# A change to a kernel

A Trainium2 kernel in Tile. Each change is traced through the code before it is run; then its result is given, and at the end why.

## The inputs

From the reference program:

~~~python
D_MODEL = 1024
BATCH = 1
SEQ = 256
DEPTH = 1
PLE_DIM = 256
D_FF = 2816
MLA_HEADS = 8
MLA_NOPE = 64
MLA_ROPE = 32
MLA_QK = MLA_NOPE + MLA_ROPE
MLA_V = 64
MLA_Q_RANK = 256
MLA_KV_RANK = 128
ROPE_THETA = 10000.0
DIFF_HEADS = 4
DIFF_QK = 64
DIFF_V = 2 * DIFF_QK
MIX_WIDTH = MLA_HEADS * MLA_V + DIFF_HEADS * DIFF_V
IN_SIZES = (MLA_Q_RANK, MLA_KV_RANK, MLA_ROPE,
            DIFF_HEADS * 2 * DIFF_QK, DIFF_HEADS * 2 * DIFF_QK, DIFF_HEADS * DIFF_V)
N_IN = sum(IN_SIZES)
IN_OFFSETS = [int(v) for v in np.cumsum(IN_SIZES)[:-1]]
Q_BLOCK = 128
EPS = 1e-6
DEPTH_2 = 2
N_EVEN = (DEPTH_2 + 1) // 2
N_ODD = DEPTH_2 // 2
HG_HEADS = 4
HG_DK = 128
HG_DV = 128
HG_WIDTH = HG_HEADS * HG_DK
HG_CHUNK = 32
CV_CH = D_MODEL - HG_HEADS * HG_DV
CV_K = 31
IN_COLS = 4 * HG_WIDTH + 2 * CV_CH
POOL_WINDOWS = (2, 4, 8, 16)
POOL_GROUPS = len(POOL_WINDOWS)
POOL_CH = D_MODEL // POOL_GROUPS
MEM_LEN = 256
XA_HEADS = 4
XA_DH = D_MODEL // XA_HEADS
LN_EPS = 1e-5
RMS_EPS = 1e-6
def setup_inputs(seed=0):
    out = dict(first_inputs(seed))
    for name, value in second_inputs(seed + 1).items():
        if name != "x":
            out[name + "_2"] = value
    return out
def setup_inputs(seed=0):
    import zlib
    import numpy as np
    out = dict(_drawn_inputs(seed))
    spreads = {}
    factors = {'g_ffn1': 5.415,
     'g_mix': 3.133,
     'g_q_lat': 8.0,
     'g_kv_lat': 8.0,
     'g_mla_q': 8.0,
     'g_mla_k': 8.0,
     'g_diff_q': 6.005,
     'g_diff_k': 6.309,
     'g_diff_sub': 5.774,
     'g_ffn2': 7.943,
     'g_ple_in': 8.0,
     'b_ple_gate': 8.0,
     'g_ple_out': 6.263,
     'lb_param_2': 6.795,
     'mem_ln_g_2': 8.0,
     'mem_ln_b_2': 5.492,
     'hg_norm_g_2': 8.0,
     'cv_b_2': 64.0,
     'cv_ln_g_2': 64.0,
     'cv_ln_b_2': 64.0,
     'pool_scale_2': 8.0}
    for name, (base, spread) in spreads.items():
        noise = np.random.default_rng([zlib.crc32(name.encode()), seed]).standard_normal(out[name].shape)
        drawn = base * np.exp(spread * noise) if base else spread * noise
        out[name] = __import__('jax').numpy.asarray(drawn.astype(out[name].dtype))
    for name, factor in factors.items():
        out[name] = (out[name] * factor).astype(out[name].dtype)
    return out
~~~

## The kernel

This version passes the check below. Parts that the changes do not touch are left out, as marked.

~~~python
import math
from collections import deque
import numpy as np
import concourse.bass as bass
import concourse.tile as tile
from concourse import mybir
F32 = mybir.dt.float32
F32R = mybir.dt.float32r
U32 = mybir.dt.uint32
AF = mybir.ActivationFunctionType
ALU = mybir.AluOpType
AX = mybir.AxisListType
P = 128
T = 256
D = 1024
NB = D // P
DFF = 2816
NF = DFF // P
RMS_EPS = 1e-6
LN_EPS = 1e-5
ALPHA = 4.0 ** 0.25
LAM_INIT = 0.2
LOOK_HI = 4
LOOK_LO = 3
RAW_BUFS = 3
W_BUFS = 6
HEAD = 4
F_TAPS = 1
D_MIX = (2, 3)
D_XA = 2
D_F2 = 1
D_P = 1
D_PP = 2
D_LB = 1
POOL_ADDS = (1, 4)
O_HEAD = 4
A_HEAD = 3
TAP_STEP = 2
D_F1 = 5
MEM_AT = 8
# ... lines 41 to 47 stand in the diff
LAG_R = 1
OUT_AT = (7, 8)
G_HEAD = 2
Q_HEAD = 3
P_HEAD = 0
C_HEAD = 2
E2_ACT = 0
TAIL_R = 0
TAIL_N = 0
F_MIX = (1, 1, 0)
F_DIFF = (0, 1, 1, 1)
MLA_LAG = 0
F_MLA = (0, 1, 0, 0, 1, 0, 0, 0, 0, 0, 0, 0)
F_GATE = 2
F_HY = (1, 0, 2, 2, 2, 1, 1)
F_POOL = (2, 2, 1, 1, 1, 1, 2, 1, 1)
# ... lines 64 to 70 stand in the diff
    return np.asarray(a).reshape(-1, P).T
def rows(a):
    v = np.asarray(a).reshape(1, -1)
    return np.broadcast_to(v, (P, v.shape[1]))
def column(*parts):
    return np.concatenate([np.asarray(v, np.float32).reshape(-1) for v in parts]).reshape(P, 1)
def vec_items():
    z32 = np.zeros(32, np.float32)
    one32 = np.ones(32, np.float32)
    items = [(n, (lambda i, n=n: blocks(i[n]))) for n in (
        "g_ffn1", "g_mix", "g_ffn2", "g_ple_in", "b_ple_gate", "g_ple_out", "g_q_lat", "g_kv_lat",
        "g_diff_sub", "hg_norm_g_2", "cv_b_2", "cv_ln_g_2", "cv_ln_b_2", "pool_scale_2",
        "mem_ln_g_2", "mem_ln_b_2", "ln_mix_g_2", "ln_mix_b_2", "ln_xa_g_2", "ln_xa_b_2",
        "ln_ffn_g_2", "ln_ffn_b_2", "lb_param_2")]
    items += [
        ("mla_q", lambda i: column(i["g_mla_q"][0][:64], one32, z32)),
        ("mla_k", lambda i: column(i["g_mla_k"][0][:64], one32, z32)),
        ("diff_q", lambda i: column(i["g_diff_q"], i["g_diff_q"])),
        ("diff_k", lambda i: column(i["g_diff_k"], i["g_diff_k"])),
        ("rope_q", lambda i: rows(i["g_mla_q"][0][64:])),
        ("rope_k", lambda i: rows(i["g_mla_k"][0][64:])),
        ("lam", lambda i: np.concatenate([rows(i["lambda_q1"]), rows(i["lambda_q2"]),
                                          rows(i["lambda_k1"]), rows(i["lambda_k2"])], axis=1)),
        ("cv_w", lambda i: np.asarray(i["cv_w_2"])[0, :, 0, :].reshape(31, 4, P)
            .transpose(2, 1, 0).reshape(P, 124)),
    ]
    return items
VEC_COLS = dict(g_ffn1=8, g_mix=8, g_ffn2=8, g_ple_in=8, b_ple_gate=8, g_ple_out=8, g_q_lat=2,
                g_kv_lat=1, g_diff_sub=1, hg_norm_g_2=4, cv_b_2=4, cv_ln_g_2=4, cv_ln_b_2=4,
                pool_scale_2=8, mem_ln_g_2=8, mem_ln_b_2=8, ln_mix_g_2=16, ln_mix_b_2=16,
                ln_xa_g_2=16, ln_xa_b_2=16, ln_ffn_g_2=16, ln_ffn_b_2=16, lb_param_2=12,
                mla_q=1, mla_k=1, diff_q=1, diff_k=1, rope_q=32, rope_k=32, lam=256, cv_w=124)
VEC_AT = {}
_n = 0
for _k, _v in VEC_COLS.items():
    VEC_AT[_k] = _n
    _n += _v
NVEC = _n
def shape_constants():
    ident = np.eye(P, dtype=np.float32)
    i = np.arange(P)
    same = (i[:, None] // 32) == (i[None, :] // 32)
    low = (same & (i[:, None] <= i[None, :])).astype(np.float32)
    up = (same & (i[:, None] > i[None, :])).astype(np.float32)
    inv = 10000.0 ** (-np.arange(0, 32, 2, dtype=np.float64) / 32)
    ang = (np.arange(T, dtype=np.float32)[:, None] * inv.astype(np.float32)[None, :])
    cos = np.cos(ang).astype(np.float32)
    sin = np.sin(ang).astype(np.float32)
    cs = np.concatenate([cos, cos, -sin, sin], axis=1).reshape(2, P, 64).transpose(1, 0, 2)
    pos = np.arange(1, 17, dtype=np.float64)
    cnt = np.concatenate([np.maximum(w / pos, 1.0) for w in (2, 4, 8, 16)]).astype(np.float32)
    const = np.concatenate([ident, low, up, cs.reshape(P, 128), np.broadcast_to(cnt, (P, 64))],
                           axis=1).astype(np.float32)
    q = np.arange(T)
    dist = np.abs(q[:, None] - q[None, :]).astype(np.float32)
    dist = dist.reshape(2, P, T).transpose(1, 0, 2).reshape(P, 2 * T)
    bias = np.stack([-(2.0 ** (-8.0 * (h + 1) / 4)) * dist for h in range(4)])
    return const, np.ascontiguousarray(bias, np.float32)
C_ID, C_LOW, C_UP, C_CS, C_CNT, NCONST = 0, 128, 256, 384, 512, 576
def act_blocks(a):
    a = np.asarray(a).reshape(T, -1)
    return np.ascontiguousarray(a.T.reshape(-1, P, T).transpose(1, 0, 2).reshape(P, -1))
class Null:
    def __getattr__(self, name):
        return self
    def __call__(self, *a, **k):
        return self
    def __getitem__(self, k):
        return self
    def __enter__(self):
        return self
    def __exit__(self, *a):
        return False
NULL = Null()
class Net:
    def __init__(self, tc=None, aps=None, order=None, dbg=None):
        self.dry = tc is None
        self.order = [] if self.dry else order
        self.packers = {}
        self.pos = 0
        self.prepped = 0
        self.rested = 0
        self.delayed = []
        self.eager = False
        self.half = {}
        self.loaded = 0
        self.ready = {}
        self.raws = {}
        self.bg = deque()
# ... lines 160 to 166 stand in the diff
            self.pe, self.ve, self.ac, self.po = (
                tc.nc.tensor, tc.nc.vector, tc.nc.scalar, tc.nc.gpsimd)
            self.chunks = chunks_of(order)
            self.chunk_of = {}
            for c, (units, _, _) in enumerate(self.chunks):
                for u in units:
                    self.chunk_of[u] = c
    def Tt(self, name, dt=F32, w=512):
        return NULL if self.dry else self.pT.tile([P, w], dt, name=name, tag="T", bufs=T_BUFS)
    def St(self, name, w=T):
        return NULL if self.dry else self.pS.tile([P, w], F32, name=name, tag="S", bufs=S_BUFS)
    def st(self, name, w):
        return NULL if self.dry else self.pst.tile([P, w], F32, name=name, tag="st%d" % w, bufs=ST_BUFS[w])
    def ps(self, name):
        return NULL if self.dry else self.pps.tile([P, 512], F32, name=name, tag="ps", bufs=8)
    def vec(self, name, c=0, n=1):
        a = VEC_AT[name] + c
        return self.vt[:, a:a + n]
    def get(self, name, u, width, whole=False):
        self.background(1)
        if self.dry:
            self.order.append((name, u, width, whole))
            return NULL, NULL
        p = self.pos
        assert self.order[p] == (name, u, width, whole), (self.order[p], name, u)
        while self.prepped < min(p + 1 + LOOK_HI, len(self.order)):
            self.prep_hi(self.prepped)
            self.prepped += 1
        while self.rested < min(p + 1 + LOOK_LO, len(self.order)):
            self.prep_lo(self.rested)
            self.rested += 1
        self.pos += 1
        self.tick()
        return self.ready.pop(p)
    def background(self, c):
        for _ in range(c):
            if self.bg:
                try:
                    next(self.bg[0])
                except StopIteration:
                    self.bg.popleft()
    def later(self, *fns):
        if self.dry or self.eager:
            for f in fns:
                f()
        else:
            self.delayed.append(list(fns))
    def tick(self):
        for fns in list(self.delayed):
            fns.pop(0)()
        self.delayed = [f for f in self.delayed if f]
# ... lines 218 to 224 stand in the diff
        units, at, width = self.chunks[c]
        if c not in self.raws:
            self.raws[c] = self.praw.tile([P, 2048], F32, name="raw", tag="raw", bufs=RAW_BUFS)
# ... lines 228 to 236 stand in the diff
        src = self.aps["wts"][at:at + P * width].rearrange("(p c) -> p c", p=P)
        self.nc.sync.dma_start(out=raw[:, :width], in_=src)
        self.raws[c] = raw
        self.loaded += 1
    def prep_hi(self, i):
        c = self.chunk_of[i]
        while self.loaded < min(c + RAW_BUFS, len(self.chunks)):
            self.load(self.loaded)
        units, _, _ = self.chunks[c]
        off = sum(self.order[j][2] for j in units if j < i)
        w = self.order[i][2]
        raw = self.raws[c][:, off:off + w]
        if self.order[i][3]:
            self.half[i] = (raw, None)
            return
        hi = self.pw.tile([P, 1024], F32R, name="hi", tag="hi", bufs=W_BUFS)
        for c in self.pieces(i, w):
            self.ac.copy(hi[:, c], raw[:, c])
        self.half[i] = (raw, hi)
    def prep_first(self):
        if not self.dry:
            self.prep_hi(self.prepped)
            self.prep_lo(self.prepped)
            self.prepped += 1
            self.rested += 1
    @staticmethod
    def pieces(i, w):
        return [slice(0, w)] if i else [slice(0, 512), slice(512, w)]
    def prep_lo(self, i):
        raw, hi = self.half.pop(i)
        w = self.order[i][2]
        if hi is None:
            self.ready[i] = (raw, None)
            return
        lo = self.pw.tile([P, 1024], F32R, name="lo", tag="lo", bufs=W_BUFS)
        for c in self.pieces(i, w):
            self.ve.tensor_tensor(lo[:, c], raw[:, c], hi[:, c].bitcast(F32), ALU.subtract)
        self.ready[i] = (hi, lo)
    def flush_bg(self):
        while self.bg:
            for _ in self.bg.popleft():
                self.tick()
        self.settle()
    def mm(self, out, a, b, start=True, stop=True, **k):
        self.pe.matmul(out, a, b, start=start, stop=stop, **k)
    def stream_T(self, *a, **k):
        for _ in self.gen_T(*a, **k):
            pass
    def stream_B(self, *a, **k):
        for _ in self.gen_B(*a, **k):
            pass
    def gen_T(self, name, tiles, src, x, evac, w=T, whole=(), xf=None):
        left = {}
        for j, k in tiles:
            left[j] = left.get(j, 0) + 1
        seen = set()
        self.packers[name] = lambda inp, u: np.concatenate(
            [src(inp, j, k) for j, k in tiles[8 * u:8 * u + 8]], axis=1)
        acc = {}
        for t, (j, k) in enumerate(tiles):
            if t % 8 == 0:
                hi, lo = self.get(name, t // 8, P * min(8, len(tiles) - t), t // 8 in whole)
            if j not in acc:
# ... lines 300 to 315 left out
            if t % 8 == 7 or t + 1 == len(tiles):
                yield
    def gen_B(self, name, K, N, kper, src, x, evac, step=None):
        self.packers[name] = lambda inp, u: np.concatenate(
            [src(inp, u * kper + i) for i in range(kper)], axis=1)
        acc = [self.ps("accB"), self.ps("accB")]
        for u in range(K // kper):
            hi, lo = self.get(name, u, kper * N)
            for i in range(kper):
                k = u * kper + i
                xk = x(k) if callable(x) else x[k]
                for t in range(2):
                    o = acc[t][:, :N]
                    xh = xk[:, t * P:(t + 1) * P]
                    xl = xk[:, T + t * P:T + (t + 1) * P]
                    c = slice(i * N, (i + 1) * N)
                    self.mm(o, xh, hi[:, c], start=(k == 0), stop=False)
                    self.mm(o, xl, hi[:, c], start=False, stop=False)
                    self.mm(o, xh, lo[:, c], start=False, stop=(k == K - 1))
            if step is not None:
                step(u)
            if u + 1 < K // kper:
                yield
        for t in range(2):
            evac(t, acc[t][:, :N])
        yield
    def split(self, src, gain=None, name="xs"):
        xs = self.Tt(name, F32R)
        self.split_into(xs, src, gain)
        return xs
    def split_all(self, src, ks, name):
        out, pend = {}, None
        for k in ks:
            v = src(k)
            xs = out[k] = self.Tt(name, F32R)
            hi = xs[:, :T]
            self.ac.copy(hi, v)
            if pend is not None:
                self.ve.tensor_tensor(*pend, ALU.subtract)
            pend = (xs[:, T:], v, hi.bitcast(F32))
        self.ve.tensor_tensor(*pend, ALU.subtract)
        return out
    def split_later(self, src, name="xs"):
        xs = self.Tt(name, F32R)
        hi = xs[:, :T]
        self.later(lambda: self.ac.copy(hi, src),
                   lambda: self.ve.tensor_tensor(xs[:, T:], src, hi.bitcast(F32), ALU.subtract))
        return xs
    def split_into(self, xs, src, gain=None):
        hi = xs[:, :T]
        if gain is None:
            self.ac.copy(hi, src)
            self.ve.tensor_tensor(xs[:, T:], src, hi.bitcast(F32), ALU.subtract)
        else:
            self.ac.activation(hi, src, AF.Copy, scale=gain)
            self.ve.scalar_tensor_tensor(xs[:, T:], src, gain, hi.bitcast(F32), ALU.mult, ALU.subtract)
    def setup(self):
        nc, po = self.nc, self.po
        if self.dry:
            self.v0 = self.vt = self.ct = self.ident = self.low = self.up = NULL
            self.ones = self.mhalf = self.ropes = self.lam = NULL
            self.mone = NULL
            return
# ... lines 379 to 385 stand in the diff
        self.ones = c.tile([P, P], F32, name="ones")
        self.mhalf = c.tile([P, 8], F32, name="mhalf")
        self.mone = c.tile([P, 2], F32, name="mone")
        po.memset(self.ones, 1.0)
        po.memset(self.mhalf, -0.5)
        po.memset(self.mone, -1.0)
        warm = self.ps("warm")
        for i in range(WARM):
            self.mm(warm[:, :P], self.ones, self.ones, start=(i == 0), stop=(i + 1 == WARM))
# ... lines 395 to 401 stand in the diff
        dg = self.Tt("dg")
        self.ve.tensor_tensor(
            dg[:, :T].rearrange("p (a b) -> p a b", a=2) if not self.dry else NULL,
            self.ident.unsqueeze(1).to_broadcast([P, 2, P]),
            cols.unsqueeze(2).to_broadcast([P, 2, P]), ALU.mult)
        return dg[:, :T]
    def bcast(self, out, dg):
        self.mm(out, self.ones, dg)
    def debug(self, name, tiles, w=T):
        if self.dbg is not None and not self.dry:
            self.dbg(self, name, tiles, w)
class Stats:
    def __init__(self, net, n, eps, sums, tail=1):
        self.net, self.n, self.eps, self.sums, self.tail = net, n, eps, sums, tail
        self.acc = [None, None]
        self.last = [[], []]
        self.k = 0
        self.z = {}
    def add(self, z):
        self.accumulate(z, self.square(z))
    def square(self, z):
        sq = self.net.St("sq")
        self.net.ac.activation(sq, z, AF.Square)
        return sq
    def accumulate(self, z, sq):
        net = self.net
        self.z[self.k] = z
        for i, v in enumerate((sq, z) if self.sums else (sq,)):
            if self.k == 0:
                self.acc[i] = v
            elif self.k < self.n - self.tail:
                if self.k == 1:
                    a = net.St("acc%d" % i)
                    net.ve.tensor_tensor(a, self.acc[i], v, ALU.add)
                    self.acc[i] = a
                else:
                    net.ve.tensor_tensor(self.acc[i], self.acc[i], v, ALU.add)
            else:
                self.last[i].append(v)
        self.k += 1
    def totals(self):
        net = self.net
        tot = net.ps("tot")
        one = net.ones[:, 0:1]
        for c in range(1 + self.tail):
            for i in ((1, 0) if self.sums else (0,)):
                v = self.last[i][c - 1] if c else self.acc[i]
                for t in range(2):
                    net.mm(tot[:, 2 * i + t:2 * i + t + 1], v[:, t * P:(t + 1) * P], one,
                           start=(c == 0 and t == 0 and i == int(self.sums)), stop=(c == self.tail),
                           skip_group_check=True)
        return tot
    def rms(self):
        net = self.net
        tot = self.totals()
        ms = net.st("ms", 2)
        r = net.st("r", 2)
        net.ve.tensor_scalar(ms, tot[:, 0:2], 1.0 / (self.n * P), self.eps, ALU.mult, ALU.add)
        net.po.tensor_tensor(r, ms, net.mhalf[:, :2], ALU.pow)
        return r
    def rms_rows(self, dg, *scales):
        net = self.net
        pb = net.ps("pb")
# ... lines 465 to 524 left out
class Norm:
    W = T + 2
    def __init__(self, net, name, off=0, delay=1, over=1.0):
        self.delay = delay
        self.net, self.g, self.b, self.off = net, name + "_g_2", name + "_b_2", off
        self.stats = Stats(net, NB, LN_EPS / over ** 2, True, TAIL_N)
        self.pend = None
        self.xs, self.keep = {}, {}
    def add(self, k, z):
        n, ve, ac, po = self.net, self.net.ve, self.net.ac, self.net.po
        W = self.W
        g, b = n.vec(self.g, self.off + k), n.vec(self.b, self.off + k)
        xs = self.xs[k] = n.Tt("xs", F32R, 2 * W)
        for i, v in enumerate((g, b)):
            c = T + i
            po.tensor_copy(xs[:, c:c + 1], v)
            po.tensor_tensor(xs[:, W + c:W + c + 1], v, xs[:, c:c + 1].bitcast(F32), ALU.subtract)
        ac.activation(xs[:, :T], z, AF.Copy, scale=g)
        sq = self.stats.square(z)
        def rest():
            ve.scalar_tensor_tensor(xs[:, W:W + T], z, g, xs[:, :T].bitcast(F32), ALU.mult, ALU.subtract)
            self.stats.accumulate(z, sq)
        if self.pend is not None:
            self.pend()
        self.pend = rest
        if k == NB - 1:
            rest()
            self.rows = Rows(n, self.stats, None, self.delay)
    def apply(self, o, name, copy):
        n, ve = self.net, self.net.ve
        R, NM = self.rows.rb
        t = n.St(name)
        c = n.st("c", 2)
        copy(c, o[:, T:T + 2])
        ve.tensor_tensor(t, o[:, :T], R, ALU.mult)
        ve.scalar_tensor_tensor(t, NM, c[:, 0:1], t, ALU.mult, ALU.add)
        return t, c[:, 1:2]
    def values(self, pace=1):
        n, ve, ac = self.net, self.net.ve, self.net.ac
        for k in range(NB):
            while not self.rows.ready:
                yield
            R, NM = self.rows.rb
            x = n.St("x")
            z = self.stats.z[k]
            ve.tensor_tensor(x, z, R, ALU.mult)
            ve.tensor_tensor(x, x, NM, ALU.add)
            g, b = n.vec(self.g, self.off + k), n.vec(self.b, self.off + k)
            n.later(lambda x=x, g=g, b=b: ac.activation(x, x, AF.Identity, scale=g, bias=b))
            self.keep[k] = x
            for _ in range(pace):
                yield
def w2(inp, name, l=0):
    return inp[name][l]
def cut(w, k, j):
    return w[k * P:(k + 1) * P, j * P:(j + 1) * P]
def row_tiles(nj, K, head=0, korder=None):
    ko = list(korder or range(K))
    t = [(j, k) for k in ko for j in range(head)]
    return t + [(j, k) for j in range(head, nj) for k in ko]
def glu_tiles(nj, K, head):
    return row_tiles(2 * nj, K, head)
def once(f):
    done = []
    def run():
        if not done:
            done.append(True)
            f()
    return run
# ... lines 594 to 611 stand in the diff
        hi = xs[:, :T]
        g = n.vec(gain, k)
        ac.activation(hi, h, AF.Copy, scale=g)
        sq = stat.square(h)
        def rest():
            ve.scalar_tensor_tensor(xs[:, T:], h, g, hi.bitcast(F32), ALU.mult, ALU.subtract)
            stat.accumulate(h, sq)
        pend.append(rest)
        while len(pend) > (1 if k < NB - 1 else 0):
            pend.pop(0)()
        return xs
    def ffn(tag, H, xs, stat, wg, wu, wd, after, between=None):
        names = (wg, wu)
        tiles = glu_tiles(NF, NB, HEAD if tag == "f1" else G_HEAD)
        hd = {}
        held = {}
        rows = Rows(n, stat, (1.0, 0.5), D_F1 if tag == "f1" else D_F2)
        def evac(j, o):
            rb = rows.rb[0]
            if j % 2 == 0:
                s = n.St("s")
                ve.tensor_tensor(s, o, rb, ALU.mult)
                act = once(lambda: ac.activation(s, s, AF.Silu))
                n.later(act)
                held[j // 2] = s, act
            else:
                s, act = held.pop(j // 2)
                act()
                ve.tensor_tensor(s, s, o, ALU.mult)
                hd[j // 2] = n.split_later(s, name="hd")
        n.stream_T(tag + "gu", tiles, lambda inp, j, k: cut(w2(inp, names[j % 2]), k, j // 2), xs,
                   rows.after(evac))
        n.settle()
        if between is not None:
            between()
        def evac2(j, o):
            h = n.St("h")
            ve.tensor_tensor(h, o, rows.rb[1], ALU.mult)
            ve.tensor_tensor(h, h, H[j], ALU.add)
            H[j] = h
            after(j, h)
        n.stream_T(tag + "d", row_tiles(NB, NF), lambda inp, j, k: cut(w2(inp, wd), k, j), hd, evac2)
    stat = n.stats(NB, RMS_EPS, False, TAIL_R)
    xs = {}
    for k in range(NB):
        g = n.v0[:, k:k + 1]
        x = xs[k] = n.Tt("xs", F32R)
        if k % 2:
            ac.activation(x[:, :T], H[k], AF.Copy, scale=g)
        else:
            ve.tensor_scalar(x[:, :T], H[k], g, None, ALU.mult)
        ve.scalar_tensor_tensor(x[:, T:], H[k], g, x[:, :T].bitcast(F32), ALU.mult, ALU.subtract)
        if k % 2:
            n.prep_first()
    sq = {}
    def squares(a, b):
        for k in range(a, b):
            sq[k] = stat.square(H[k])
    def sums(a, b):
        for k in range(a, b):
            stat.accumulate(H[k], sq[k])
    n.later(lambda: squares(0, 4), lambda: (squares(4, 8), sums(0, 4)), lambda: sums(4, 8))
    n.later(*[lambda: None] * 8, n.setup_rest)
    stat2 = n.stats(NB, RMS_EPS, False, TAIL_R)
# ... lines 676 to 679 left out
    def ple_input():
        for _ in range(30):
            yield
        for k in range(2):
            pt = n.St("pt")
            n.nc.gpsimd.dma_start(out=pt, in_=aps["pT"][:, k * T:(k + 1) * T])
# ... lines 686 to 689 left out
    ffn("f1", H, xs, stat, "w_ffn1_gate", "w_ffn1_up", "w_ffn1_down", after1)
    n.debug("h1", [H[k] for k in range(NB)])
# ... lines 692 to 695 left out
    def evac_out(j, o):
        h = n.St("h")
        ve.tensor_tensor(h, H[j], o, ALU.add)
        H[j] = h
        x3[j] = enter(j, h, stat3, "g_ffn2")
    def out(yo):
        return n.gen_T("wout", row_tiles(NB, NB, O_HEAD, [4, 5, 6, 7, 0, 1, 2, 3]),
                       lambda inp, j, k: cut(w2(inp, "w_out"), k, j), yo, evac_out)
# ... lines 704 to 708 left out
    n.debug("h2", [H[k] for k in range(NB)])
# ... lines 710 to 719 left out
    def ple_norm(prow):
        while not prow.ready:
            yield
        for j in range(NB):
            ve.scalar_tensor_tensor(pp[j], pp[j], n.vec("g_ple_out", j), prow.rb[0], ALU.mult, ALU.mult)
            yield
    def ple_proj():
        n.stream_T("pproj", row_tiles(NB, 2), lambda inp, j, k: cut(w2(inp, "w_ple_proj"), k, j), px, evac_p)
        n.bg.append(ple_norm(Rows(n, pstat, (1.0,), D_PP)))
    ffn("f2", H, x3, stat3, "w_ffn2_gate", "w_ffn2_up", "w_ffn2_down", after2, ple_proj)
    n.debug("h3", [H[k] for k in range(NB)])
# ... lines 731 to 733 left out
    def evac_g(j, o):
        s = n.St("gate")
        ve.tensor_tensor(s, o, row4.rb[0], ALU.mult)
        ac.activation(s, s, AF.Sigmoid, bias=n.vec("b_ple_gate", j))
        H[j] = h = n.St("h")
# ... lines 739 to 744 left out
    HP = list(H)
    lb[2]()
    n.nc.scalar.preload_act_table_set("sigmoid_and_others")
    n.stream_T("pgate", row_tiles(NB, NB, P_HEAD), lambda inp, j, k: cut(w2(inp, "w_ple_gate"), k, j), x4,
               row4.after(evac_g))
    n.settle()
    n.debug("h4", [H[k] for k in range(NB)])
    return H, x5, lb
def three(n, ap, a):
    return NULL if n.dry else ap.rearrange("p (a b) -> p a b", a=a)
def over(n, ap, b):
    return NULL if n.dry else ap.unsqueeze(2).to_broadcast([P, ap.shape[1], b])
def inv_rms(n, ss, count):
    w = ss.shape[1] if not n.dry else 0
    n.ve.tensor_scalar(ss, ss, 1.0 / count, RMS_EPS, ALU.mult, ALU.add)
    n.po.tensor_tensor(ss, ss, n.mhalf[:, :w], ALU.pow)
def softmax_parts(n, S, bias=None, scale=1.0, sums=None):
    ve, ac = n.ve, n.ac
    mx = n.st("mx", 2)
    src = S
    if bias is None:
# ... lines 766 to 768 left out
    else:
        src = n.Tt("sb")
        for t in range(2):
            c = slice(t * T, (t + 1) * T)
            ve.tensor_tensor_reduce(src[:, c], S[:, c], bias[:, c], 1.0, -3.0e38, ALU.add, ALU.max,
# ... lines 774 to 777 left out
    for t in range(2):
        c = slice(t * T, (t + 1) * T)
        ac.activation(E[:, c], src[:, c], AF.Exp, bias=mx[:, t:t + 1], scale=scale,
# ... lines 781 to 793 left out
def mixer(n, xm, stat, filler, out):
# ... lines 795 to 797 left out
    for nm in ("rope_q", "rope_k"):
        tab = n.St("rope")
        g = n.vec(nm, 0, 32)
        cs = three(n, n.ct[:, C_CS:C_CS + 128], 2)
        tb = three(n, tab[:, :128], 2)
        if not n.dry:
# ... lines 804 to 809 left out
    lam = n.vec("lam", 0, 256)
# ... lines 811 to 814 left out
    po.tensor_scalar(small[:, 3:4], n.vec("mla_q"), 96.0 ** -0.5, None, ALU.mult)
    po.tensor_scalar(small[:, 4:5], n.vec("diff_q"), 0.125, None, ALU.mult)
    po.tensor_scalar(small[:, 5:6], n.vec("g_diff_sub"), 1.0 - LAM_INIT, None, ALU.mult)
    bias = []
    for h in range(4):
        b = n.Tt("bias")
        n.nc.gpsimd.dma_start(out=b, in_=n.aps["bias"][h])
        bias.append(b)
    rm = []
    def rmix():
        return NULL if n.dry else rm[0]
# ... lines 826 to 843 left out
    def scale0():
        r = rmix()
        cf = n.st("cf", 6)
        ve.tensor_tensor(three(n, cf, 3), three(n, ss0, 3),
                         NULL if n.dry else r.unsqueeze(1).to_broadcast([P, 3, 2]), ALU.mult)
# ... lines 849 to 863 left out
    win = lambda a, b: (lambda inp, k: w2(inp, "w_in")[k * P:(k + 1) * P, a:b])
# ... lines 865 to 883 left out
    def latents():
        for k in range(3):
# ... lines 886 to 888 left out
            lx[k] = n.split(o[:, :T], n.vec("g_q_lat", k) if k < 2 else n.vec("g_kv_lat"), name="lx")
# ... lines 890 to 894 left out
    def heads(tl):
        return NULL if n.dry else tl[:, :384].rearrange("p (h d) -> p h d", h=4)
# ... lines 897 to 917 left out
    def rope2(t, o, ss):
# ... lines 919 to 921 left out
        if n.dry:
# ... lines 923 to 943 left out
    def up(name, heads_, size, a, b):
        return lambda inp, k: np.ascontiguousarray(
            w2(inp, name)[k * P:(k + 1) * P].reshape(P, heads_, size)[:, :, a:b]).reshape(P, -1)
# ... lines 947 to 954 left out
    def dtrans(h):
        for nm, src, gain in (("q", qd, small[:, 4:5]), ("k", kd, n.vec("diff_k"))):
            o = n.ps("dT")
            for t in range(2):
                pe.transpose(o[:, t * P:(t + 1) * P], src[t][:, h * P:(h + 1) * P], n.ident)
# ... lines 960 to 964 left out
    def mtrans(h):
        for nm, src, gain in (("q", Q, small[:96, 3:4]), ("k", K, n.vec("mla_k")[:96])):
            o = n.ps("mT")
            for t in range(2):
                c = (h % 4) * 96
                pe.transpose(o[:96, t * P:(t + 1) * P], src[t, h // 4][:, c:c + 96], n.ident)
# ... lines 971 to 976 left out
    def diff_s(h):
        parts = []
        for m in range(2):
            S = n.ps("S")
            rws = slice(64 * m, 64 * m + 64)
            for t in range(2):
                n.mm(S[:, t * T:(t + 1) * T], dT["q", h][rws, t * P:(t + 1) * P], dT["k", h][rws, :])
            parts.append(softmax_parts(n, S, bias[h]))
        state["D", h] = parts
    def diff_c(h):
# ... lines 987 to 990 left out
        for t in range(2):
            c = slice(t * T, (t + 1) * T)
# ... lines 993 to 1048 left out
    def mla_s(h):
        S = n.ps("S")
# ... lines 1051 to 1067 left out
    def mla_half(g):
        s = sums[g]
        ve.reciprocal(s, s)
        for t in range(2):
            if t not in mD:
                mD[t] = n.Tt("mD")
            c = slice(256 * g, 256 * g + 256)
# ... lines 1075 to 1109 left out
def mem_norm(n):
    ve, ac = n.ve, n.ac
    out = {}
    def run():
# ... lines 1114 to 1116 left out
        for k in range(NB):
            m = n.St("mem")
            n.nc.gpsimd.dma_start(out=m, in_=n.aps["memT"][:, k * T:(k + 1) * T])
# ... lines 1120 to 1129 left out
        for k in range(NB):
# ... lines 1131 to 1134 left out
            ac.activation(x, x, AF.Identity, scale=n.vec("mem_ln_g_2", k), bias=n.vec("mem_ln_b_2", k))
# ... lines 1136 to 1138 left out
class Lazy:
    def __init__(self, n, st, g, b, off=0, keep=None):
        self.n, self.st, self.g, self.b, self.off = n, st, g, b, off
# ... lines 1142 to 1154 left out
    def make(self, k):
# ... lines 1156 to 1163 left out
        g, b = n.vec(self.g, self.off + k), n.vec(self.b, self.off + k)
        ac.activation(x, t, AF.Identity, scale=g, bias=b)
        xs = self.xs[k] = n.Tt("xs", F32R)
        ac.activation(xs[:, :T], t, AF.Identity, scale=g, bias=b)
        ve.tensor_tensor(xs[:, T:], x, xs[:, :T].bitcast(F32), ALU.subtract)
def mem_kv(n, l, mx):
    KT, V = {}, {}
    def run():
        n.packers["xk%d" % l] = lambda inp, u: np.concatenate(
            [cut(w2(inp, "xa_wk_2", l), k, u) for k in range(NB)], axis=1)
        for j in range(NB):
            o = n.ps("kT")[:, :T]
            hi, lo = n.get("xk%d" % l, j, 1024)
            for k in range(NB):
                c = slice(k * P, (k + 1) * P)
# ... lines 1179 to 1184 left out
        for half in range(2):
            nm = "xv%d%d" % (l, half)
            n.packers[nm] = lambda inp, u, half=half: np.concatenate(
                [w2(inp, "xa_wv_2", l)[k * P:(k + 1) * P, half * 512:(half + 1) * 512]
                 for k in (2 * u, 2 * u + 1)], axis=1)
            acc = [n.ps("vB"), n.ps("vB")]
            for u in range(4):
                hi, lo = n.get(nm, u, 1024)
                for i in range(2):
                    k = 2 * u + i
                    c = slice(512 * i, 512 * i + 512)
# ... lines 1196 to 1225 left out
def lower_bound(n):
    ac, ve = n.ac, n.ve
    lp = n.vec("lb_param_2", 0, 12)
# ... lines 1229 to 1240 left out
    def spread():
        ve.tensor_tensor(three(n, dg, 4), NULL if n.dry else n.ident.unsqueeze(1).to_broadcast([P, 4, P]),
                         over(n, lt[:, 24:28], P), ALU.mult)
    def bounds():
# ... lines 1245 to 1247 left out
        ac.activation(OML, pl, AF.Identity, scale=-1.0, bias=n.ones[:, 0:1])
    return LB, OML, lambda: n.later(*[lambda: None] * D_LB, spread, lambda: None, bounds)
def hybrid(n, H, xs, filler, lb):
    ac, ve, po, pe = n.ac, n.ve, n.po, n.pe
    LB, OML, _ = lb
    win = lambda a: (lambda inp, k: w2(inp, "ab_w_in_2")[k * P:(k + 1) * P, a:a + 512])
    winT = lambda cols: (lambda inp, j, k: w2(inp, "ab_w_in_2")[k * P:(k + 1) * P, cols(j):cols(j) + P])
# ... lines 1255 to 1267 left out
    def taps():
        for pair in ((0, 1), (2, 3)):
# ... lines 1270 to 1273 left out
            for k in range(31):
                for c in pair:
                    a, u, w = cv[c], up[c], n.vec("cv_w", 31 * c + k)
                    if k == 0:
                        ve.tensor_scalar(a, u[:, 0:T], w, n.vec("cv_b_2", c), ALU.mult, ALU.add)
# ... lines 1279 to 1297 left out
    gc = n.gen_T("hc", row_tiles(8, NB, C_HEAD), winT(lambda j: 2048 + 512 * (1 - j % 2) + P * (j // 2)), xs,
                 evac_c, whole=WHOLE_C, xf=H)
# ... lines 1300 to 1342 left out
    n.stream_T("hq", row_tiles(4, NB), winT(lambda j: P * j), xs, evac_q,
               whole=WHOLE_Q, xf=H)
    Sst = {}
    def state_step(c):
        n.background(F_TAPS)
        t, r = c // 4, slice(32 * (c % 4), 32 * (c % 4) + 32)
# ... lines 1349 to 1355 left out
        else:
            for h in range(4):
                q = slice(h * P, (h + 1) * P)
# ... lines 1359 to 1362 left out
    def scores(t):
        o = n.ps("sc")
        for h in range(4):
            c = slice(t * P, (t + 1) * P)
# ... lines 1367 to 1370 left out
        if not n.dry:
# ... lines 1372 to 1374 left out
    def outs(t):
        o = O[t] = n.ps("O")
        for h in range(4):
            q = slice(h * P, (h + 1) * P)
            n.mm(o[:, q], sc[t][:, q], iv[t][:, q], start=(h == 0), stop=False, skip_group_check=True)
    def inter(c):
        t, r = c // 4, slice(32 * (c % 4), 32 * (c % 4) + 32)
        for h in range(4):
            q = slice(h * P, (h + 1) * P)
            n.mm(O[t][r, q], qt[h][:, 32 * c:32 * c + 32], Sst[c][:, q], start=False, stop=True,
                 skip_group_check=True, tile_position=(0, 32 * (c % 4)))
    def onorm(t):
        sq = n.Tt("sq")
        ss = n.st("ss", 4)
        for h in range(4):
            q = slice(h * P, (h + 1) * P)
            ac.activation(sq[:, q], O[t][:, q], AF.Square, accum_out=ss[:, h:h + 1])
        inv_rms(n, ss, 128)
        def rest():
            u = n.Tt("on")
            for h in range(4):
                q = slice(h * P, (h + 1) * P)
# ... lines 1397 to 1422 left out
    n.stream_T("hg", row_tiles(4, NB), winT(lambda j: 1536 + P * j), xs, evac_g,
               whole=WHOLE_G, xf=H)
# ... lines 1425 to 1430 left out
    def gated(h):
# ... lines 1432 to 1435 left out
        ve.scalar_tensor_tensor(y, o[:, :T], n.vec("hg_norm_g_2", h), sg[h], ALU.mult, ALU.mult)
# ... lines 1437 to 1440 left out
    def normed(k):
# ... lines 1442 to 1445 left out
        ac.activation(t, t, AF.Silu, scale=n.vec("cv_ln_g_2", c), bias=n.vec("cv_ln_b_2", c))
# ... lines 1447 to 1450 left out
def cross(n, l, ln, KT, V, evac_o):
    ac, ve, po, pe = n.ac, n.ve, n.po, n.pe
    qT = {}
    def evac_q(j, o):
        t, c = ln.apply(o, "qT", ve.tensor_copy)
        n.later(lambda: ac.activation(t, t, AF.Identity, bias=c))
        qT[j] = t
    gq = n.gen_T("xq%d" % l, row_tiles(NB, NB, Q_HEAD), lambda inp, j, k: cut(w2(inp, "xa_wq_2", l), k, j),
                 ln.xs, ln.rows.after(evac_q), Norm.W)
    st, yo = {}, {}
    def sc(h):
        S = n.ps("S")
# ... lines 1463 to 1467 left out
    def pd(h):
# ... lines 1469 to 1471 left out
        for t in range(2):
            c = slice(t * T, (t + 1) * T)
# ... lines 1474 to 1487 left out
    def wo_src(inp, j, k):
        return cut(w2(inp, "xa_wo_2", l), k, j)
# ... lines 1490 to 1520 left out
def second_block(n, H, xs, KT, V, filler, lb):
# ... lines 1522 to 1531 left out
    X = {k: H[k] for k in range(NB)}
    for l in range(2):
        ln = Norm(n, "ln_mix", l * NB, D_MIX[l], ALPHA if l else 1.0)
        if l == 0:
            yo, late = hybrid(n, X, xs, filler, lb)
            late()
            n.stream_T("abo", row_tiles(NB, NB, A_HEAD), lambda inp, j, k: cut(w2(inp, "ab_w_out_2"), k, j),
                       yo, residual(X, ln.add))
        else:
            sc = n.st("psc", 8)
            po.tensor_scalar(sc, n.vec("pool_scale_2", 0, NB), 1.0 / ALPHA, None, ALU.mult)
# ... lines 1543 to 1550 left out
        def evac(j, o):
            t, c = ln.apply(o, "s", ac.copy)
            if j % 2 == 0:
                act = once(lambda: ac.activation(t, t, AF.Silu, bias=c))
# ... lines 1555 to 1562 left out
        n.stream_T("g%d" % l, row_tiles(2 * NF, NB, G_HEAD),
                   lambda inp, j, k, l=l: cut(w2(inp, ("ffn_wg_2", "ffn_wu_2")[j % 2], l), k, j // 2),
# ... lines 1565 to 1568 left out
        n.debug("xa%d" % l, [X[k] for k in range(NB)])
        st = n.stats(NB, LN_EPS, True, TAIL_D[l])
        n.stream_T("d%d" % l, row_tiles(NB, NF), lambda inp, j, k, l=l: cut(w2(inp, "ffn_wd_2", l), k, j),
# ... lines 1572 to 1582 left out
        else:
# ... lines 1584 to 1590 left out
            def finish(k):
# ... lines 1592 to 1594 left out
                ac.activation(x, ts[k], AF.Identity, scale=n.vec("ln_ffn_g_2", NB + k),
                              bias=n.vec("ln_ffn_b_2", NB + k))
                n.nc.sync.dma_start(out=n.aps["out"][:, k * T:(k + 1) * T], in_=x)
# ... lines 1598 to 1604 left out
def pool_mixer(n, X, xs, evac, filler):
# ... lines 1606 to 1608 left out
    def values(pair):
# ... lines 1610 to 1612 left out
        for k in pair:
            ve.tensor_tensor(ts[k], ts[k], lz.pb[:, T:], ALU.add)
            ac.activation(X[k], ts[k], AF.Identity, scale=n.vec(lz.g, k), bias=n.vec(lz.b, k))
    def windows(pair):
        g = pair[0] // 2
        w = 2 << g
        src, sh = {k: pad[k] for k in pair}, 1
        while sh < w:
            for k in pair:
                d = n.St("ws", 272)
                ve.tensor_tensor(d[:, 2 * sh - 1:272], src[k][:, 2 * sh - 1:272],
                                 src[k][:, sh - 1:272 - sh], ALU.add)
                src[k] = d
            sh *= 2
        c = C_CNT + 16 * g
        for k in pair:
            ve.tensor_tensor(src[k][:, 16:16 + w - 1], src[k][:, 16:16 + w - 1], n.ct[:, c:c + w - 1],
                             ALU.mult)
        for k in pair:
            ve.scalar_tensor_tensor(src[k][:, 16:272], src[k][:, 16:272], 1.0 / w, X[k], ALU.mult,
                                    ALU.subtract)
            px[k] = src[k][:, 16:272]
    pairs = [(k, k + 1) for k in range(0, NB, 2)]
    values(pairs[0])
    for i, pair in enumerate(pairs):
        if i + 1 < len(pairs):
            values(pairs[i + 1])
        filler.fill(F_POOL[1 + 2 * i])
        windows(pair)
        filler.fill(F_POOL[2 + 2 * i])
    n.debug("ffn0", [X[k] for k in range(NB)])
    n.stream_T("pool", row_tiles2(), lambda inp, j, k: pool_cut(inp, j, k), None, evac,
               whole=(0, 1), xf=px)
def row_tiles2():
    return [(j, 2 * (j // 2) + i) for j in range(NB) for i in range(2)]
def pool_cut(inp, j, k):
    return inp["pool_w_2"][0, j // 2][(k % 2) * P:(k % 2 + 1) * P, (j % 2) * P:(j % 2 + 1) * P]
def whole(n):
    memx, gen = mem_norm(n)
    n.bg.append(gen)
    KT, V, gens = {}, {}, {}
    for l in range(2):
        KT[l], V[l], gens[l] = mem_kv(n, l, memx)
    filler = Filler(gens[0], gens[1])
    H, xs, lb = first_block(n, filler)
    second_block(n, H, xs, KT, V, filler, lb)
def chunks_of(order):
    out, at = [], 0
    for i in range(0, len(order), 2):
        units = list(range(i, min(i + 2, len(order))))
        width = sum(order[u][2] for u in units)
        out.append((units, at, width))
        at += P * width
    return out
def plan():
    n = Net()
    whole(n)
    return n.order, n.packers
def pack_inputs(inputs, order, packers):
    inp = {k: np.asarray(v) for k, v in inputs.items()}
    parts = []
    for units, _, _ in chunks_of(order):
        parts.append(np.concatenate([packers[order[u][0]](inp, order[u][1]) for u in units], axis=1).reshape(-1))
    const, bias = shape_constants()
    vecs = {k: f(inp) for k, f in vec_items()}
# ... lines 1678 to 1685 stand in the diff
def build(tc, aps, order, dbg=None):
    net = Net(tc, aps, order, dbg)
    with tc.tile_pool(name="c", bufs=1) as pc, tc.tile_pool(name="raw", bufs=RAW_BUFS) as praw, \
            tc.tile_pool(name="w", bufs=W_BUFS) as pw, tc.tile_pool(name="T", bufs=T_BUFS) as pT, \
            tc.tile_pool(name="S", bufs=S_BUFS) as pS, tc.tile_pool(name="st", bufs=8) as pst, \
            tc.tile_pool(name="ps", bufs=8, space=bass.MemoryType.PSUM) as pps, tc.manual_schedule():
        net.pc, net.praw, net.pw, net.pT, net.pS, net.pst, net.pps = pc, praw, pw, pT, pS, pst, pps
        whole(net)
    assert net.pos == len(order)
def kernel(**inputs):
    import concourse.bacc as bacc
    from concourse.bass_utils import run_bass_kernel_spmd
    order, packers = plan()
    arrays = pack_inputs(inputs, order, packers)
    nc = bacc.Bacc("TRN2", target_bir_lowering=False, num_devices=1)
    aps = {k: nc.dram_tensor(k, v.shape, mybir.dt.from_np(v.dtype), kind="ExternalInput").ap()
           for k, v in arrays.items()}
    aps["out"] = nc.dram_tensor("out", [P, NB * T], F32, kind="ExternalOutput").ap()
    with tile.TileContext(nc) as tc:
        build(tc, aps, order)
    r = run_bass_kernel_spmd(nc, [arrays], core_ids=[0])
    y = r.results[0]["out"]
    return np.ascontiguousarray(y.reshape(P, NB, T).transpose(2, 1, 0)).reshape(1, T, D)
~~~

## The check

Each version is built for the chip and then run in the instruction-level simulator with its race detector on. The run must end, and the outputs must be finite and agree with the reference within bounds. A version can fail by a data race, a semaphore race, a deadlock, NaN or inf, wrong values, a read of memory that it has not written, or a refusal by the build. The simulator fills memory that was never written with NaN and refuses most reads of bytes that still belong to an earlier tile. Tile gives a tile its slot at its first write; tiles of one tag take their slots in the order in which the code first writes them, while other ready work may be reordered; a deadlock over slots is found when the kernel is built. The race detector takes semaphore waits and drains, with what follows from them, as order. Queue order serves between TensorE's matmuls and transposes, except in the row-tile case below; on another engine it does not order a compute instruction's write after an earlier compute instruction's read, whatever the distance. It also counts as data races, when nothing orders them, two engines on one PSUM bank and 32-partition quadrant, reads included; two matmuls from different row tiles of one tiling mode into one bank and quadrant; and two Pool instructions in which different Q7 cores both read or both write the same 16 partitions, the cores being counted from each operand's start partition. A wait on an engine's compute instruction covers its earlier compute instructions. Most reads of SBUF or PSUM bytes last written under another tensor's name are refused, padding included.

## Change 1, to the kernel above

~~~diff
--- before.py
+++ after.py
@@ -41,7 +41,7 @@
 TAIL_D = (1, 1)
 TAIL_C = 0
 X_Q = (5, 1, 1)
-WARM = 10
+WARM = 14
 MT_AT = 5
 LAG_Q = 1
 LAG_N = 1
@@ -64,7 +64,7 @@
 WHOLE_C = ()
 WHOLE_Q = (1, 2, 3)
 WHOLE_G = (0,)
-T_BUFS = 42
+T_BUFS = 41
 S_BUFS = 33
 ST_BUFS = {2: 48, 4: 12, 6: 4, 8: 12, 32: 6, 64: 2}
 def blocks(a):
@@ -160,7 +160,7 @@
         self.dbg = dbg
         if self.dry:
             self.nc = self.tc = NULL
-            self.aps = {k: NULL for k in ("xT", "pT", "memT", "vec0", "vec", "const", "bias", "wts", "out")}
+            self.aps = {k: NULL for k in ("xT", "pT", "memT", "vec", "const", "bias", "wts", "out")}
             self.pe = self.ve = self.ac = self.po = NULL
         else:
             self.tc, self.nc, self.aps = tc, tc.nc, aps
@@ -218,7 +218,7 @@
     def settle(self):
         while self.delayed:
             self.tick()
-    def load_unit(self, u):
+    def load_unit(self, u, queue=None):
         if self.dry:
             return
         c = self.chunk_of[u]
@@ -228,9 +228,8 @@
             self.loaded += 1
         off = sum(self.order[j][2] for j in units if j < u)
         src = self.aps["wts"][at:at + P * width].rearrange("(p c) -> p c", p=P)
-        for s in self.pieces(u, self.order[u][2]):
-            s = slice(off + s.start, off + s.stop)
-            self.nc.sync.dma_start(out=self.raws[c][:, s], in_=src[:, s])
+        s = slice(off, off + self.order[u][2])
+        (queue or self.nc.sync).dma_start(out=self.raws[c][:, s], in_=src[:, s])
     def load(self, c):
         units, at, width = self.chunks[c]
         raw = self.praw.tile([P, 2048], F32, name="raw", tag="raw", bufs=RAW_BUFS)
@@ -379,7 +378,6 @@
         c = self.pc
         self.vt = c.tile([P, NVEC], F32, name="vt")
         self.ct = c.tile([P, NCONST], F32, name="ct")
-        nc.sync.dma_start(out=self.ct[:, :P], in_=self.aps["const"][:, :P])
         self.ident = self.ct[:, C_ID:C_ID + P]
         self.low = self.ct[:, C_LOW:C_LOW + P]
         self.up = self.ct[:, C_UP:C_UP + P]
@@ -395,7 +393,7 @@
     def setup_rest(self):
         if not self.dry:
             self.nc.sync.dma_start(out=self.vt, in_=self.aps["vec"])
-            self.nc.sync.dma_start(out=self.ct[:, P:], in_=self.aps["const"][:, P:])
+            self.nc.sync.dma_start(out=self.ct, in_=self.aps["const"])
     def stats(self, *a):
         return Stats(self, *a)
     def spread(self, cols):
@@ -594,18 +592,18 @@
 def first_block(n, filler):
     ac, ve, po, pe = n.ac, n.ve, n.po, n.pe
     aps = n.aps
+    xa, xb = ((NULL, NULL) if n.dry else
+              (n.pc.tile([P, NB + 4 * T], F32, name="xa"), n.pc.tile([P, 4 * T], F32, name="xb")))
+    n.nc.sync.dma_start(out=xa, in_=aps["xT"][:, :NB + 4 * T])
+    n.load_unit(0, n.nc.scalar)
     n.nc.scalar.preload_act_table_set("silu_and_others")
-    n.v0 = NULL if n.dry else n.pc.tile([P, NB], F32, name="v0")
-    n.nc.sync.dma_start(out=n.v0, in_=aps["vec0"])
-    H = []
-    for k in range(0, NB, 2):
-        two = n.Tt("x")
-        n.nc.sync.dma_start(out=two, in_=aps["xT"][:, k * T:(k + 2) * T])
-        H += [two[:, :T], two[:, T:]]
-        n.load_unit(k // 2)
-    n.load_unit(4)
+    n.load_unit(1)
+    n.nc.sync.dma_start(out=xb, in_=aps["xT"][:, NB + 4 * T:])
+    for u in range(2, 6):
+        n.load_unit(u)
+    n.v0 = xa[:, :NB]
+    H = [xa[:, NB + k * T:NB + (k + 1) * T] for k in range(4)] + [xb[:, k * T:(k + 1) * T] for k in range(4)]
     n.setup()
-    n.load_unit(5)
     pend = []
     def enter(k, h, stat, gain):
         xs = n.Tt("xs", F32R)
@@ -1678,8 +1676,7 @@
     for k in VEC_COLS:
         assert vecs[k].shape == (P, VEC_COLS[k]), (k, vecs[k].shape)
     return {
-        "xT": act_blocks(inp["x"]), "pT": act_blocks(inp["p"]), "memT": act_blocks(inp["mem_2"]),
-        "vec0": np.ascontiguousarray(vecs["g_ffn1"], np.float32),
+        "xT": np.concatenate([np.asarray(vecs["g_ffn1"], np.float32), act_blocks(inp["x"])], axis=1), "pT": act_blocks(inp["p"]), "memT": act_blocks(inp["mem_2"]),
         "vec": np.ascontiguousarray(np.concatenate([vecs[k] for k in VEC_COLS], axis=1), np.float32),
         "const": const, "bias": bias, "wts": np.concatenate(parts),
     }
~~~

### Trace

1. The hunks, in order.
 - `WARM` goes from 10 to 14: more matmuls into the one `warm` PSUM tile.
 - `T_BUFS` goes from 42 to 41: one slot fewer in tag "T".
 - The dry `aps` loses "vec0".
 - `load_unit` takes a `queue`, and each unit becomes one DMA instead of `pieces`.
 - `setup` loses the DMA into `ct[:, :P]`.
 - `setup_rest` now loads all of `ct` instead of `ct[:, P:]`.
 - `first_block`: new constant tiles `xa` [128, 1032] and `xb` [128, 1024] replace four T tiles and `v0`. Unit 0 goes on the scalar queue, and units 2 to 5 follow `xb`.
 - `pack_inputs`: `g_ffn1` is joined in front of `xT`, and "vec0" is gone.

2. `WARM`. `start=(i == 0), stop=(i + 1 == WARM)` gives a start on trip 0 and a stop on trip 13. Trip 7 does neither. All 14 write `warm[:, :P]` from `ones`, which `po.memset(self.ones, 1.0)` writes above. Nothing printed reads `warm` as data. Closed.

3. `load_unit`. For u=0: c=0, off=0. For u=1: c=0, off is the width of unit 0. For u=5: c=2, off is the width of unit 4. The slices are disjoint within each `raw` tile, and three chunks use RAW_BUFS = 3 slots. Together the slices cover what the pieces covered. `prep_hi` reads `self.raws[c][:, off:off + w]` with the same `off`. The Trainium skill names SP and ACT as HWDGE issuers for plain copies, so `n.nc.scalar` is legal. Units 0 and 1 share one tile from two queues, which have no completion order between them, but their bytes do not overlap and Tile makes the readers' waits. Closed.

4. `xa`, `xb` and `xT`. The host array has 8 + 8*256 = 2056 columns. `xa` takes columns 0 to 1031 and `xb` takes 1032 to 2055, which is 1024 columns. H[0] = `xa[:, 8:264]`, H[3] = `xa[:, 776:1032]`, H[4] = `xb[:, 0:256]`, H[7] = `xb[:, 768:1024]`. `v0 = xa[:, :8]` holds `blocks(g_ffn1)`, of shape (128, 8), as the old `vec0` did. Both tiles are filled by whole-tile DMAs before the k loop reads them. In the dry run every name is NULL, and `aps["xT"]` is still a key. "vec0" has no other printed reader. Closed.

5. Space, as growth is about 6 KB.
 - Constants: vt 648*4 = 2592, ct 2304, ones 512, mhalf 32, mone 32 (padded), xa 4128, xb 4096: 13696.
 - raw 3*8192 = 24576; hi and lo 2*6*4096 = 49152.
 - T: the widest printed tile is `Norm`'s 2*258 = 516 columns, 2064 bytes, 2080 padded to 32; times 41 is 85280.
 - S: widest printed 272 columns, 1088; times 33 is 35904.
 - st, padded to 32: 1536 + 384 + 128 + 384 + 768 + 512 = 3712.
 - Sum: 212320 bytes, against about 208 KiB by the Trainium skill's SBUF page.
 It fits by about 500 bytes on the printed widths. With 42 T slots it would be 214400 and would not, so the cut to 41 belongs to the new tiles. Wider tiles in left-out lines cannot be excluded. Open but not a finding.

6. T slots. Does 41 starve a later phase? The four "x" tiles that lived in T until H was replaced are gone, so the FFN-1 phase needs four fewer. A typical later load is 22 `hd` plus 8 `xs` plus whatever memory tiles remain. The exact live sets in the mixer and hybrid lie in left-out lines. No overflow follows from what is printed.

7. `ct`. Who writes `ident` now? `self.ident = self.ct[:, C_ID:C_ID + P]` with C_ID = 0, and the only remaining writer is `dma_start(out=self.ct, in_=self.aps["const"])` in `setup_rest`. It is queued by `n.later(*[lambda: None] * 8, n.setup_rest)`, so it is traced on the ninth `tick`. Ticks come from `get`; `prep_first` makes none. The write is therefore traced in the get of unit u=8 of "f1gu", before that unit's matmuls.

8. Who reads `ident` first? `spread` has `self.ident.unsqueeze(1).to_broadcast([P, 2, P])`, and `rms_rows(self, dg, *scales)` takes such a diagonal. FFN 1 builds `Rows(n, stat, (1.0, 0.5), D_F1 ...)` with D_F1 = 5, and its evac uses `rows.rb[0]`. The body of `Rows` is left out, so the exact tick must come from elsewhere. The question is whether `spread` can fall at tick 9 or later.

9. PSUM bounds that tick. `glu_tiles(22, 8, 4)` is `row_tiles(44, 8, 4)`: four head accumulators over 8 k, 32 tiles, units 0 to 3; then one accumulator per unit. `ps` has 8 slots of one tag. No accumulator can be evacuated before `rb` exists, as `ve.tensor_tensor(s, o, rb, ALU.mult)` shows.
 - After unit 3: 4 accumulators wait.
 - After unit 6: 7 wait.
 - After unit 7, which is just before tick 9: 8 wait, filling all 8 slots.
 `rms_rows` needs `pb = net.ps("pb")`. Were `pb` first written at tick 9 or later, it would be the ninth tile: it would wait for an accumulator's release, and that release waits for evac, which waits for `pb`. The passing kernel does not deadlock, so its `pb` is written by tick 8 at the latest. The diagonal that feeds it, and so the read of `ident`, comes no later. A `later` list with delay 5 fits: the sums end at tick 3 and the Rows steps start around tick 6.

10. Could an eager path change this? If the left-out `after` drained with `settle`, that too pops one function per list per tick, so a Rows step due before tick 9 still precedes `setup_rest`. Could `after` copy accumulators out of PSUM first? Nothing printed does so, and evac takes `o` straight with `rb`. The removed `dma_start(out=self.ct[:, :P], ...)` was the one write ahead of this read, and its presence apart from the late `ct[:, P:]` load agrees with an early reader.

11. Consequence. In the changed code VectorE's `tensor_tensor` in `spread` reads `ct[:, 0:128]` while no instruction traced before it has written any byte of `ct`. Tile makes dependencies from traced order, so the later DMA becomes a write after that read and cannot supply it. The tile has not even had a first write to give it a slot. The read is of unwritten memory on every schedule. Had it gone ahead, NaN would run through `bcast` into `rb`.

12. Other early `ct` readers (`low`, `up`, C_CS, C_CNT) sit in the mixer and second block, after tick 9. `vt` is still loaded in `setup_rest` as before. These close.

13. Weighing. The space margin and the T count are possible faults resting on unseen lines. The `ident` read before `setup_rest` follows from the tick count and the bank count, and is met in the first FFN on every schedule. The forecast is a refusal for a read of memory never written; the residual doubt lies in the left-out `Rows`.

Verdict before the run: it reads memory that it has not written, or goes out of bounds (chance of passing: 10 in 100).

### Result

The version read memory that it had not written, or went out of bounds.

~~~text
RuntimeError: Attempt to read data for sbuf tensor ct_93 (id: 12) accessed memory that's uninitialized
~~~

## Trying a fix

Steps 7 to 11 already found this fault. The message's `ct_93` is the tile `ct`, whose first 128 columns are `ident`; id 12 only labels it. The repair must supply those columns before `spread`, so the single `const` load moves to `setup`.

~~~diff
--- before.py
+++ after.py
@@ -379,4 +379,5 @@
         self.vt = c.tile([P, NVEC], F32, name="vt")
         self.ct = c.tile([P, NCONST], F32, name="ct")
+        nc.sync.dma_start(out=self.ct, in_=self.aps["const"])
         self.ident = self.ct[:, C_ID:C_ID + P]
         self.low = self.ct[:, C_LOW:C_LOW + P]
@@ -394,5 +395,4 @@
         if not self.dry:
             self.nc.sync.dma_start(out=self.vt, in_=self.aps["vec"])
-            self.nc.sync.dma_start(out=self.ct, in_=self.aps["const"])
     def stats(self, *a):
         return Stats(self, *a)
~~~

All 576 columns of `ct` are now written in `setup`, before any `get` and so before `spread`, and every reader waits for that one DMA. It follows the unit loads on the sync queue and adds no tile or bytes. `vt` keeps its old load point, and `v0` comes from `xa`. The remaining risk is a later fault that the stop hid, such as a consequence of 41 T slots in left-out lines. Chance of passing: 90 in 100.

The patched version passed the check.

The run confirms that every read of `ct` now finds written bytes and that 41 T slots and the new tiles pass; the patched version was not run on a chip. The patch cures the fault. It gives up the late load: readers of `ident` now wait for all 576 columns, where the earlier split asked for 128. Restoring that split would be another place to mend. The two hunks were tested together, neither alone.

## Why change 1 failed

The rule comes from the check, under which memory never written may as a rule not be read, and from the traced order in the code: Tile draws dependencies from that order, so a read traced before the only write cannot be made to wait for it. Before the change, the early DMA of `ct[:, :P]` in `setup` stood before every reader. That the reader is `spread` stays likely, since the message names no instruction.

On a chip (not run) the read would take whatever bytes SBUF held, and the row scales would be wrong, so the harm is real.

The trace in hindsight. The forecast was right. Steps 7 to 9 decided it and hold: sole writer on the ninth tick, and eight banks filled by 4 + 4 accumulators after unit 7, so the diagonal must come sooner. Recounted: `xT` 8 + 2048 = 2056 columns, `xa` 1032, `xb` 1024; the space sum 13696 + 24576 + 49152 + 85280 + 35904 + 3712 = 212320, about 500 under about 212,800. All agree.

The result settles the doubt about an early read of `ct`. The patched version passed with the same `xa`, `xb` and 41 slots, so the space doubt of step 5 and the slot doubt of step 6 close. Steps 8 to 10 leaned on the left-out body of `Rows`; step 9 replaced it by a bank count plus the fact that the earlier kernel passes.

To carry over. When a change merges a split load into a later, delayed one, count the ticks to the delayed write and find the first read of each part of the tile; each part must be written before its first read is traced.
